# A change to a kernel

A Trainium2 kernel in Tile. Each change is traced through the code before it is run; then its result is given, and at the end why.

## The inputs

From the reference program:

~~~python
D_MODEL = 1024
BATCH = 1
SEQ = 512
DEPTH = 1
DEC_BATCH = 8
DEC_SEQ = 4
PAST_LEN = 1024
PAGE_SIZE = 128
SSM_HEADS = 8
SSM_HEAD_DIM = 64
D_SSM = SSM_HEADS * SSM_HEAD_DIM
SSM_GROUPS = 2
D_STATE = 64
CONV_W = 4
CONV_DIM = D_SSM + 2 * SSM_GROUPS * D_STATE
SSD_CHUNK = 128
NSA_HEADS = 8
NSA_KV_HEADS = 2
HEAD_DIM = 64
D_NSA = NSA_HEADS * HEAD_DIM
KV_DIM = NSA_KV_HEADS * HEAD_DIM
N_KV_PROJ = 6
CMP_STRIDE = 16
CMP_BLOCK = 2 * CMP_STRIDE
CMP_HIDDEN = 128
SEL_BLOCK = 64
SEL_TOP_N = 16
WINDOW = 512
Q_BLOCK = 64
N_BRANCH = 3
ROPE_THETA = 10000.0
D_FF = 2816
D_MIX = D_SSM + D_NSA
IN_SPLITS = (D_SSM, CONV_DIM, SSM_HEADS, D_NSA, N_KV_PROJ * KV_DIM, NSA_HEADS * N_BRANCH)
IN_OFFSETS = tuple(int(v) for v in np.cumsum(IN_SPLITS)[:-1])
D_IN = sum(IN_SPLITS)
ALPHA = (2.0 * DEPTH) ** 0.25
BETA = (8.0 * DEPTH) ** -0.25
LN_EPS = 1e-5
RMS_EPS = 1e-5
NEG_INF = -1e30
kernel_name = "hymba_ssd_nsa_macaron_deepnorm_step"
~~~

The reference program's inputs, by name, type and shape:

~~~text
x_prompt: float32 [1, 512, 1024]
x_sample: float32 [8, 4, 1024]
cache_k_cmp: float32 [1, 80, 128, 2, 64]
cache_v_cmp: float32 [1, 80, 128, 2, 64]
cache_k_slc: float32 [1, 80, 128, 2, 64]
cache_v_slc: float32 [1, 80, 128, 2, 64]
cache_k_win: float32 [1, 8, 512, 2, 64]
cache_v_win: float32 [1, 8, 512, 2, 64]
state_ssm: float32 [1, 8, 8, 64, 64]
state_conv: float32 [1, 8, 3, 768]
page_table: int32 [8, 8]
w_in: float32 [1, 1024, 2592]
b_gate: float32 [1, 24]
conv_w: float32 [1, 4, 768]
conv_b: float32 [1, 768]
dt_bias: float32 [1, 8]
a_log: float32 [1, 8]
d_skip: float32 [1, 8]
ssm_norm_w: float32 [1, 512]
cmp_k_w1: float32 [1, 32, 64, 128]
cmp_k_w2: float32 [1, 128, 64]
cmp_k_pe: float32 [1, 32, 64]
cmp_v_w1: float32 [1, 32, 64, 128]
cmp_v_w2: float32 [1, 128, 64]
cmp_v_pe: float32 [1, 32, 64]
w_out: float32 [1, 1024, 1024]
ln1_g: float32 [1, 1024]
ln1_b: float32 [1, 1024]
ln2_g: float32 [1, 1024]
ln2_b: float32 [1, 1024]
ln3_g: float32 [1, 1024]
ln3_b: float32 [1, 1024]
ffn1_w_gate: float32 [1, 1024, 2816]
ffn1_w_up: float32 [1, 1024, 2816]
ffn1_w_down: float32 [1, 2816, 1024]
ffn2_w_gate: float32 [1, 1024, 2816]
ffn2_w_up: float32 [1, 1024, 2816]
ffn2_w_down: float32 [1, 2816, 1024]
~~~

## The kernel

This version passes the check below. Parts that the changes do not touch are left out, as marked.

~~~python
# ... lines 1 to 6 stand in the diff
from concourse import mybir
from concourse._compat import with_exitstack
import concourse._compat as _compat
def _warn_once_fixed(msg, *args, **kwargs):
    kwargs.pop("level", None)
_compat.warn_once_per_call_stack = _warn_once_fixed
# ... lines 13 to 22 left out
OP = mybir.AluOpType
AX = mybir.AxisListType
HP, HS = 256, 16
HT = HP + HS
D, KD = 1024, 8
DFF, KF = 2816, 22
ALPHA = 2.0 ** 0.25
LN_EPS = 1e-5
# ... lines 31 to 33 left out
def _consts():
# ... lines 35 to 63 left out
    c["sel"] = sel.reshape(128, 256)
# ... lines 65 to 70 left out
    cum = np.zeros((128, 2, 128))
    for qd in range(2):
        for t in range(4):
            s = qd * 16 + b_of * 4 + t
# ... lines 75 to 80 stand in the diff
    half = 32
    inv = (10000.0 ** (-np.arange(half) / half)).astype(f)
    pos = np.zeros((2, HT))
# ... lines 84 to 86 left out
    ang = (pos.reshape(-1).astype(f)[None, :] * inv[p % 32][:, None]).astype(f)
# ... lines 88 to 99 left out
P_OFF = {}
_n = 0
for _k, _w in P_COLS:
    P_OFF[_k] = (_n, _n + _w)
    _n += _w
P_N = _n
# ... lines 106 to 116 left out
class Weights:
    def __init__(self, nc, pool, units, dma, ahead):
        self.nc, self.pool, self.units, self.dma, self.n = nc, pool, units, dma, 0
        self.raw, self.raws = [], None
        self.ahead = ahead
    def fetch(self, ap):
        _, nk, m = ap.shape
# ... lines 124 to 128 left out
    def get(self, pool=None):
        nc, ap = self.nc, self.units[self.n]
        hi, lo = ((pool or self.pool).tile([128, 8, 128], F32R, name=n, bufs=1 if pool else 3) for n in ("w_hi", "w_lo"))
        if isinstance(ap, str):
            self.n += 1
            _, nk, m = self.ahead.units[ap].shape
# ... lines 135 to 141 left out
        _, nk, m = ap.shape
# ... lines 143 to 145 left out
class Ahead:
    def __init__(self, nc, pool, units):
        self.nc, self.units = nc, units
        self.parts = {n: [pool.tile([128, 8, 128], F32, name=f"{p}_{n}") for p in ("high", "rest")] for n in units}
    def run(self, W, pool):
# ... lines 151 to 153 left out
        for i, n in enumerate(names):
            _, nk, m = self.units[n].shape
            hi = pool.tile([128, 8, 128], F32R, name="a_hi", bufs=2)
# ... lines 157 to 165 left out
def step_kernel(ctx, tc, I, O, stop=99):
    nc = tc.nc
    MUL, ADD, SUB, MAX = OP.mult, OP.add, OP.subtract, OP.max
    PS = bass.MemoryType.PSUM
    keep = ctx.enter_context(tc.tile_pool(name="keep", bufs=1))
    wpool = ctx.enter_context(tc.tile_pool(name="wpool", bufs=3))
    def f32(t):
        return t.bitcast(F32)
    def cst(tile_, k, eng=nc.sync, rows=128):
        a, b = C_OFF[k]
        eng.dma_start(tile_[:rows], I["cst"][:rows, a:b])
    def split(hi, lo, src):
        nc.scalar.activation(hi, src, AF.Copy)
        nc.vector.tensor_tensor(lo, src, f32(hi), op=SUB)
    def pcol(k):
        a, b = P_OFF[k]
        return par[:, a:b]
    par = keep.tile([128, P_N], F32, name="par")
    ident = keep.tile([128, 128], F32, name="ident")
    ones = keep.tile([128, 128], F32, name="ones")
    eps1 = keep.tile([128, 1], F32, name="eps1")
    eps4 = keep.tile([128, 1], F32, name="eps4")
    XH, XL = [None] * KD, [None] * KD
    def new_x(d):
        XH[d] = keep.tile([128, 2, HT + 2], F32R, name=f"XH{d}", tag=f"XH{d}")
        XL[d] = keep.tile([128, 2, HT + 2], F32R, name=f"XL{d}", tag=f"XL{d}")
# ... lines 192 to 221 left out
    ahead = Ahead(nc, ctx.enter_context(tc.tile_pool(name="rests", bufs=1, space=bass.MemoryType.DRAM)), named)
# ... lines 223 to 225 left out
    with tc.tile_pool(name="xload", bufs=1) as xp:
# ... lines 227 to 243 left out
    def gemm(ps, wt, rhs, nk, k0=0, start=True, stop=True, m=128):
        hi, lo = wt
        rh, rl = rhs
        for k in range(nk):
            b = start and k == 0
            e = stop and k == nk - 1
            nc.tensor.matmul(ps, hi[:, k, :m], rh(k0 + k), start=b, stop=False)
            nc.tensor.matmul(ps, hi[:, k, :m], rl(k0 + k), start=False, stop=False)
            nc.tensor.matmul(ps, lo[:, k, :m], rh(k0 + k), start=False, stop=e)
    def xcols(h, wide):
        n = HT + 2 if (wide and h == 0) else HT
        return (lambda k: XH[k][:, h, :n]), (lambda k: XL[k][:, h, :n]), n
    def padd(out, a, b):
        nc.gpsimd.tensor_tensor(out, a, b, op=ADD)
# ... lines 258 to 277 stand in the diff
                if self.to_x:
# ... lines 279 to 286 stand in the diff
                nc.vector.scalar_tensor_tensor(XL[d][:, h, :HT], s[:, h], self.g[:, d:d + 1],
                                               f32(XH[d])[:, h, :HT], op0=MUL, op1=SUB)
            else:
                nc.vector.tensor_scalar(self.y[d][:, h], s[:, h], self.g[:, d:d + 1], None, op0=MUL)
            for acc, v in ((self.accS, s), (self.accQ, q)):
                if last and not self.to_x:
                    self.rest.append(v[:, h.start])
                elif d == 0:
                    nc.vector.tensor_copy(acc[:, h], v[:, h])
# ... lines 296 to 311 stand in the diff
                    nc.tensor.matmul(ps, ones, r, start=False, stop=True)
                self.rest = []
                mq = pool.tile([128, 2, HT], F32, name="ln_mq", bufs=1)
                nc.scalar.activation(mq[:, 1], pm, AF.Square, scale=1.0 / D)
# ... lines 316 to 324 stand in the diff
            if h == 0:
                nc.vector.tensor_copy(cw, ps[:m, HT:HT + 2])
# ... lines 327 to 340 stand in the diff
            if pre is None:
                side = ahead.run(W, fp)
            else:
                W.raws = fp, 3
            with tc.tile_pool(name="ffn_g", bufs=1) as gp:
                for f in range(KF):
                    if f > 1:
                        next(side, None)
                    sg = {}
                    for which in range(2):
# ... lines 351 to 361 stand in the diff
                                src = gp.tile([128, HT], F32, name="fold_o", bufs=2)
                                pre.fold(ps, h, cw, src, gp)
                            if which == 0:
                                sg[h] = gp.tile([128, HT], F32, name="sg", bufs=3)
                                if pre is None:
                                    nc.scalar.activation(sg[h], src, AF.Silu)
                                else:
                                    nc.scalar.activation(sg[h], src, AF.Silu, bias=cw[:, 1:2])
                            else:
                                hf = gp.tile([128, HT], F32, name="hf", bufs=2)
                                if pre is None:
                                    nc.vector.tensor_tensor(hf, src, sg[h], op=MUL)
                                else:
                                    nc.vector.scalar_tensor_tensor(hf, src, cw[:, 1:2], sg[h], op0=ADD, op1=MUL)
                                split(hH[:, f, h], hL[:, f, h], hf)
            with tc.tile_pool(name="ffn_d", bufs=1) as dp:
                nrm = Norm(dp, *post, eps4, to_x=not last)
                tab = dp.tile([128, 1], F32, name="tab")
                nc.scalar.activation(tab, f32(hH)[:, KF - 1, 1, 0:1], AF.Sqrt, scale=0.0, bias=eps1)
                for d in range(KD):
                    for _ in range(3 if d == 0 else 2):
                        next(side, None)
                    t = dp.tile([128, 2, HT], F32, name="res", bufs=2)
# ... lines 385 to 392 stand in the diff
                             min(8, KF - 8 * i), 8 * i, start=i == 0, stop=i == 2)
                    def residual(h):
                        nc.vector.scalar_tensor_tensor(t[:, h], t[:, h], 2.0 * ALPHA, ps[h][:, :HT],
                                                       op0=MUL, op1=ADD)
                    if d < KD - 1:
                        for i in range(3):
                            for h in range(2):
                                down(i, h)
# ... lines 401 to 407 stand in the diff
                            for i in range(3):
                                down(i, h)
# ... lines 410 to 416 stand in the diff
                                    nc.scalar.activation(u, nrm.nmr[:, h], AF.Identity, scale=nrm.g[:, e:e + 1],
                                                         bias=nrm.b[:, e:e + 1])
                                    nc.vector.tensor_tensor(y, y, nrm.rstd[:, h], op=MUL)
                                    nc.vector.tensor_tensor(y, y, u, op=ADD)
                                    nc.sync.dma_start(O["y"][h, :, e], y)
# ... lines 422 to 428 stand in the diff
    def rope_swap(dst, src):
        for q in range(4):
            o, i = slice(q * 32, q * 32 + 32), slice((q ^ 1) * 32, (q ^ 1) * 32 + 32)
            if q % 2:
                nc.scalar.activation(dst[o], src[i], AF.Copy)
            else:
                nc.vector.tensor_copy(dst[o], src[i])
    def gelu2(x, pool, n):
        p = x.shape[0]
        a = pool.tile([128, n], F32, name="ge_a", bufs=1)
        nc.scalar.activation(a[:p], x, AF.Square)
        nc.vector.tensor_scalar(a[:p], a[:p], 0.044715, 1.0, op0=MUL, op1=ADD)
        nc.vector.tensor_tensor(a[:p], a[:p], x, op=MUL)
        nc.scalar.activation(a[:p], a[:p], AF.Tanh, scale=GELU_C)
        nc.vector.scalar_tensor_tensor(a[:p], a[:p], 1.0, x, op0=ADD, op1=MUL)
        return a
    def mix(n1):
        class S:
            pass
# ... lines 448 to 454 stand in the diff
            S.dta = mp.tile([128, 5, 8], F32, name="dta")
            S.qbd = mp.tile([128, 2, 4, 32], F32, name="qbd")
            S.newk = mp.tile([128, 2, 2, HS], F32, name="newk")
# ... lines 458 to 463 stand in the diff
            nc.vector.memset(S.zero, 0.0)
            nc.gpsimd.memset(S.qbd, 0.0)
            cst(S.triu, "triu")
            S.pages = pool(es, "pages")
            S.QS = pool(es, "mix_o").tile([128, 8, 2, HT], F32R, name="QS")
            S.oH, S.oL = (S.QS.rearrange("p (k i) h c -> p i k h c", i=2)[:, i] for i in range(2))
            S.vrow = mp.tile([128, 8], I32, name="vrow")
            vrf = mp.tile([128, 9], F32, name="vrf")
            nc.gpsimd.dma_start(S.vrow, I["ptabv"])
            cst(vrf[:, 8:9], "sub16")
# ... lines 474 to 476 left out
            with ExitStack() as ea:
# ... lines 478 to 487 left out
                nc.gpsimd.dma_start(S.mk[:, :, 0], I["cst"][:, slice(*C_OFF["mcmp"])].rearrange("p (a b) -> p a b", a=4))
                nc.gpsimd.dma_start(S.md, I["cst"][:, slice(*C_OFF["mdiag"])])
                cst(S.anyc, "anyc")
                nc.vector.tensor_copy(S.idb, ident)
                with ExitStack() as e:
                    ec, S.more = ExitStack(), None
                    steps = {"k": compress_sample(S, pool(ec, "mixk"), pp)}
                    with ExitStack() as e0:
                        kvq = proj_kvq(n1, S, pool(e0, "mixa"), pp)
                        for step in T0_ORDER:
# ... lines 498 to 503 stand in the diff
                        if step == "x" and "x" not in steps:
                            ec.close()
                            xp_ = pool(es, "mix_x")
                            S.xs = xp_.tile([128, 6, 512], F32, name="xs")
                            S.xq = xp_.tile([128, 6, 32], F32, name="xq")
                            steps.update(attend_sample(S, pool(es, "mixe"), pp))
                            steps["x"] = proj_x(n1, S, pool(e, "mixw"), pp)
                        next(steps[step])
                if stop <= 1.3:
                    return
            S.z = pool(es, "mix_z").tile([128, 4, 2, HT], F32, name="z")
            with ExitStack() as e:
                gp = pool(e, "mixc")
                steps.update(c=ssd_prompt(S, gp, pp), s=ssd_sample(S, gp, pp))
                for step in T2_ORDER:
                    if step in steps:
                        next(steps[step])
                    elif step[0] == "z":
                        proj_z(n1, S, gp, pp, int(step[1]))
                    else:
                        h = int(step[1])
                        if h == 0:
                            t = [S.pages.tile([128, 7, HT], F32R, name="m", tag="pg", bufs=3) for _ in range(3)]
# ... lines 527 to 533 stand in the diff
                            nc.scalar.activation(hi, S.z[:, k, h], AF.Identity, scale=nw)
                            nc.vector.scalar_tensor_tensor(lo, S.z[:, k, h], nw, f32(hi), op0=MUL, op1=SUB)
            if stop <= 1.5:
# ... lines 537 to 570 stand in the diff
            t = gp.tile([128, 2, HT], F32, name="pj_u", bufs=2)
            out = ((t[:m], slice(0, HT)),)
        elif len(out) == 1:
            t = out[0][0]
        else:
            t = gp.tile([128, 2, HT], F32, name="pj_t", bufs=1)
        base = gp.tile([128, 2, HT], F32, name="pj_b", bufs=1)
        cw = gp.tile([128, 2], F32, name="pj_cw", bufs=3)
        for h in range(2):
            ps = pp.tile([128, 512], F32, name="pj", tag=tag, bufs=bufs)
            rh, rl, n = xcols(h, True)
# ... lines 582 to 595 stand in the diff
        cst(cos.rearrange("p a b -> p (a b)"), "cos")
        cst(sin.rearrange("p a b -> p (a b)"), "sin")
        cT = [gp.tile([128, 8, 66], F32, name=f"cT{i}") for i in range(2)]
        for kv in range(2):
            pe = pcol("pe")[:, kv * 16:kv * 16 + 16].rearrange("p (a s) -> p s a", a=2)
            nc.vector.tensor_copy(cT[kv][:, :, 64:66], pe)
        cmp_ = compress_prompt(S, cT, gp, pp)
        def tile_(name):
            t = IN_TILES.index(name)
            u = proj(n1, gp, pp)
# ... lines 606 to 615 left out
            if name in ("kc", "vc"):
                c = cT[name == "vc"]
                for g in range(2):
                    for s2 in range(2):
                        src = v[g * 64:g * 64 + 64, :, :HP].rearrange("p h (n s t) -> p h n s t", n=16, s=8, t=2)
                        for h in range(2):
                            dst = c[s2 * 64:s2 * 64 + 64, :, g * 32 + h * 16:g * 32 + h * 16 + 16].rearrange("p s n -> p n s")
                            nc.scalar.activation(dst, src[:, h, :, :, s2], AF.Copy)
            elif name in ("ks", "kw"):
                br = int(name == "kw")
                nc.vector.tensor_copy(S.newk[:, :, br], v[:, :, HP:])
                for g in range(2):
                    r, o = slice(g * 64, g * 64 + 64), slice(64 - g * 64, 128 - g * 64)
                    hi, lo = (S.K[r, br, g, i].rearrange("p (h c) -> p h c", h=2) for i in range(2))
# ... lines 630 to 634 left out
                pt = pp.tile([128, 4, 2, 64], F32, name="tp", bufs=2)
# ... lines 636 to 638 left out
            else:
                i = int(name[1])
                for h2 in range(2):
# ... lines 642 to 648 left out
                    dst = S.qbd[g * 64:g * 64 + 64, :, :, g * 16:g * 16 + 16].rearrange(
                        "p h b (t r) -> p h b t r", r=4)
                    src = v[h2 * 64:h2 * 64 + 64, :, HP:].rearrange("p h (b t) -> p h b t", b=4)
# ... lines 652 to 663 left out
    def compress_prompt(S, cT, gp, pp):
        w2 = pcol("w2")
        for kv in range(2):
# ... lines 667 to 669 left out
            ps = pp.tile([128, 2, 128], F32, name="mm", bufs=2)
# ... lines 671 to 680 left out
            px = pp.tile([128, 512], F32, name="tp", bufs=2)
# ... lines 682 to 688 left out
            po = pp.tile([128, 512], F32, name="tp", bufs=2)
            if kv == 0:
# ... lines 691 to 693 left out
                for g in range(2):
                    src = kc[:, g * 32:g * 32 + 32]
                    for dup in range(2):
                        nc.scalar.activation(S.Kc[dup * 64:dup * 64 + 64, g, 0], src, AF.Copy)
                    lo_ = gp.tile([64, 32], F32R, name="cp_lo", bufs=2)
                    nc.vector.tensor_tensor(lo_, src, f32(S.Kc)[0:64, g, 0], op=SUB)
                    for dup in range(2):
                        nc.sync.dma_start(f32(S.Kc)[dup * 64:dup * 64 + 64, g, 1], f32(lo_))
            else:
                for g in range(2):
                    nc.tensor.matmul(po[0:32, g * 64:g * 64 + 64], ge[:, g * 32:g * 32 + 32], w2[:, 64:128],
                                     start=True, stop=True)
# ... lines 706 to 720 stand in the diff
        e = gp.tile([128, 5, 24], F32, name="dg_e")
        nc.vector.tensor_tensor(e, dg[:, :, 8:32], bg[:, None, :].to_broadcast([128, 5, 24]), op=ADD)
# ... lines 723 to 728 stand in the diff
        c = gp.tile([128, 5, 8], F32, name="sp_c")
        nc.vector.tensor_tensor(x, dg[:, :, 0:8], pcol("dtb")[:, None, :].to_broadcast([128, 5, 8]), op=ADD)
        nc.vector.tensor_scalar(b, x, -1.0, None, op0=MUL)
        nc.vector.tensor_tensor(a, x, b, op=MAX)
        nc.scalar.activation(a, a, AF.Exp, scale=-1.0)
        nc.vector.tensor_scalar(b, a, 2.0, None, op0=ADD)
        nc.vector.reciprocal(b, b)
# ... lines 736 to 744 left out
        nc.vector.tensor_tensor(S.dt, x, c, op=ADD)
# ... lines 746 to 786 left out
        proj(n1, gp, pp, ((z, slice(0, HT)),), tag="mm", bufs=2)
        e = gp.tile([128, 2, HT], F32, name="si_e", bufs=1)
        nc.scalar.activation(e, z, AF.Tanh, scale=0.5)
        nc.vector.scalar_tensor_tensor(z, e, 1.0, z, op0=ADD, op1=MUL)
    def attend_prompt(S, gp, pp):
        def bank():
            return pp.tile([128, 512], F32, name="sc", bufs=3)
        def turn():
            return pp.tile([128, 512], F32, name="tp", bufs=2)
# ... lines 796 to 840 left out
                    pv = pp.tile([128, 4, 128], F32, name="pv", bufs=1)
# ... lines 842 to 881 left out
            pt = pp.tile([128, 512], F32, name="sc", bufs=3)
# ... lines 883 to 887 left out
            pt = pp.tile([128, 512], F32, name="sc", bufs=3)
# ... lines 889 to 910 left out
                pe_ = pp.tile([128, 4, 128], F32, name="sc", bufs=3)
# ... lines 912 to 943 left out
    def ssd_sample(S, gp, pp):
# ... lines 945 to 957 left out
        pt = pp.tile([128, 512], F32, name="sc", bufs=3)
# ... lines 959 to 963 left out
        pt = pp.tile([128, 512], F32, name="sc", bufs=3)
# ... lines 965 to 980 left out
        sc = gp.tile([128, 2, 4], F32, name="sc_s")
# ... lines 982 to 1000 left out
        y = pp.tile([128, 4, 128], F32, name="pv", bufs=1)
# ... lines 1002 to 1012 left out
        for qd in range(2):
            yi = pp.tile([128, 4, 128], F32, name="pv", bufs=1)
# ... lines 1015 to 1023 left out
            pt = pp.tile([128, 512], F32, name="sc", bufs=3)
            for rh in range(2):
                nc.tensor.transpose(pt[:, rh * 128:rh * 128 + 128], yis[:, rh * 2:rh * 2 + 2], ident)
            for rh in range(2):
                for g in range(2):
                    src = pt[:, rh * 128:rh * 128 + 128].rearrange("p (b x) -> p b x", b=4)[:, :, g * 4:g * 4 + 4]
# ... lines 1030 to 1035 left out
        pt = pp.tile([128, 512], F32, name="sc", bufs=3)
# ... lines 1037 to 1040 left out
        for gr in range(4):
            if gr % 2 == 0:
                bx = gp.tile([32, 8, 64], F32, name="bx")
                nc.vector.tensor_tensor(bx, oneB[:, :, None].to_broadcast([32, 8, 64]),
                                        bs[:, gr // 2][:, None, :].to_broadcast([32, 8, 64]), op=MUL)
            u_ = pp.tile([128, 4, 128], F32, name="sc", bufs=3)
            nc.tensor.matmul(u_, xt[:, gr * 2:gr * 2 + 2], bx, start=True, stop=True)
            h0b = gp.tile([128, 8, 64], F32, name="h0b", tag="e", bufs=3)
            nc.sync.dma_start(h0b, I["h0b"][:, gr])
            pmul(h0b, h0b, ex[:, gr][:, :, None].to_broadcast([128, 8, 64]))
# ... lines 1051 to 1057 stand in the diff
        pm = pp.tile([128, 512], F32, name="sc", bufs=3)
        for k in (0, 2):
            sq = gp.tile([128, 2, HT], F32, name="rm_q", tag="si_e", bufs=1)
            nc.scalar.activation(sq, S.z[:, k:k + 2, h], AF.Square)
            for i in range(2):
                nc.tensor.matmul(pm[:, :HT], ones, sq[:, i], start=k + i == 0, stop=k + i == 3)
# ... lines 1064 to 1069 stand in the diff
        with ExitStack() as e:
            if len(last_page) > 8:
                e.enter_context(tc.issue_after(last_page[-5]))
            _, at = nc.values_load_multi_w_load_instructions(
                ptab[0:1, b * 8:b * 8 + 8], engines=(mybir.EngineType.SP,), min_val=0, max_val=NPAGE - 1,
                skip_runtime_bounds_check_because="the table holds numbers of the pool's pages")
        for i in range(8):
            d = nc.sync.dma_start(dst[:, i], src[bass.ds(at[i], 1)].rearrange("o p c -> p (o c)"))
# ... lines 1078 to 1090 left out
    def compress_sample(S, gp, pp):
        w2 = pcol("w2")
        units = []
        for pr in range(4):
# ... lines 1095 to 1098 left out
            for kv in range(2):
                if pr == 0:
                    units.append([W.get(), W.get(pool=S.more if kv else None)])
                wts = units[kv]
# ... lines 1103 to 1109 left out
                ps = pp.tile([128, 2, 2, 2, 64], F32, name="mm", bufs=2)
# ... lines 1111 to 1118 left out
                po = pp.tile([128, 512], F32, name="tp", bufs=2)
# ... lines 1120 to 1125 left out
                dst = S.vcS[:, pr] if kv else S.kcT[:, pr * 2:pr * 2 + 2].rearrange("p b c -> p (b c)")
                nc.scalar.activation(dst, po[:, :128], AF.Copy, scale=0.5)
                yield
        S.kwin = window(S, "kwin", 0)
        S.kslc = [selected(S, b) for b in (0, 2)]
        yield
    def attend_sample(S, gp, pp):
# ... lines 1133 to 1137 left out
        def quad(qd):
# ... lines 1139 to 1147 left out
                return pp.tile([128, 512], F32, name="tp", bufs=2)
# ... lines 1149 to 1157 left out
            ps = scores()
# ... lines 1159 to 1224 left out
                pt = pp.tile([128, 4, 128], F32, name="tp", bufs=2)
# ... lines 1226 to 1229 left out
            pt = pp.tile([128, 4, 128], F32, name="tp", bufs=2)
# ... lines 1231 to 1236 left out
            pt = pp.tile([128, 4, 128], F32, name="tp", bufs=2)
# ... lines 1238 to 1254 left out
            def blocks(bs, stop):
                for b in bs:
                    r, _, bb = rows(b)
# ... lines 1258 to 1271 left out
            pt = pp.tile([128, 4, 128], F32, name="tp", bufs=2)
            nc.tensor.transpose(pt[:, 0], os_, ident)
            o_ = gp.tile([128, 4, HS], F32, name="as_t", bufs=2)
            for h in range(8):
                g, r = h // 4, h % 4
                src = pt[g * 64:g * 64 + 64, 0].rearrange("p (b g t r) -> p b g t r", b=4, g=2, t=4)[:, :, g, :, r]
                dst = o_[(h % 2) * 64:(h % 2) * 64 + 64, h // 2].rearrange("p (b t) -> p b t", t=4)
                (nc.scalar.copy if h % 2 else nc.vector.tensor_copy)(dst, src)
            split(S.oH[:, :, qd, HP:], S.oL[:, :, qd, HP:], o_)
            yield
        return {"a": quad(0), "b": quad(1)}
# ... lines 1283 to 1289 stand in the diff
    return w.reshape(k // 128, 128, n // m, m).transpose(2, 1, 0, 3)
def _cols(a):
    return a.reshape(-1, 128).T
def _layout(x):
    import numpy as np
    o = {}
    xp, xsm = x["x_prompt"][0].T, x["x_sample"].reshape(32, D).T
    xt = np.concatenate([np.concatenate([xp[:, h * HP:h * HP + HP], xsm[:, h * HS:h * HS + HS]], 1)
                         for h in range(2)], 1)
    o["x"] = xt.reshape(KD, 128, 2, HT).transpose(2, 1, 0, 3)
    for n in "12":
        o["wg" + n] = _tiles(x[f"ffn{n}_w_gate"][0])
        o["wu" + n] = _tiles(x[f"ffn{n}_w_up"][0])
        o["wd" + n] = _tiles(x[f"ffn{n}_w_down"][0])
    w = x["w_in"][0]
    o["win"] = np.concatenate([_tiles(w[:, IN_COL[t]:IN_COL[t] + 128]) for t in IN_TILES], 0)
    o["wdg"] = _tiles(np.concatenate([w[:, 1280:1288], w[:, 2568:2592]], 1), 32)[0]
    o["wout"] = _tiles(x["w_out"][0])
    o["w1"] = np.stack([x[f"cmp_{n}_w1"][0][h * 16:h * 16 + 16].reshape(8, 128, 128).transpose(1, 0, 2)
                        for n in "kv" for h in range(2)])
    pe = np.concatenate([x[f"cmp_{n}_pe"][0].reshape(16, 128).T for n in "kv"], 1)
    par = dict(cw=x["conv_w"][0].reshape(4, 6, 128).transpose(2, 1, 0).reshape(128, 24), cb=_cols(x["conv_b"][0]),
               dsk=_cols(np.repeat(x["d_skip"][0], 64)), nw=_cols(x["ssm_norm_w"][0]), pe=pe,
# ... lines 1313 to 1318 stand in the diff
    o["cst"] = C_ARR
    p = np.stack([x[f"cache_{n}_cmp"][0].reshape(NPAGE, 8, 8, 2, _KV, _N) for n in "kv"], 1)
    o["cmp"] = p.transpose(0, 4, 6, 1, 3, 5, 2).reshape(NPAGE, 128, 256)
    o["kslc"] = x["cache_k_slc"][0].reshape(NPAGE, 128, 128).transpose(0, 2, 1)
    o["vslc"] = x["cache_v_slc"][0].reshape(NPAGE * 16, 1024)
    o["kwin"] = x["cache_k_win"][0].reshape(8, 512, 128).transpose(2, 0, 1)
    o["vwin"] = x["cache_v_win"][0].reshape(8, 4, 128, 128).transpose(2, 0, 1, 3).reshape(128, 8, 512)
    h0 = x["state_ssm"][0].reshape(8, 2, 2, 2, 64, 64)
    o["h0a"] = h0.transpose(1, 5, 0, 2, 3, 4).reshape(128, 8, 256)
    o["h0b"] = h0.transpose(3, 4, 1, 2, 0, 5).reshape(128, 4, 8, 64)
# ... lines 1329 to 1334 left out
def _unlay(o):
# ... lines 1336 to 1351 left out
    pm = o["pssm"].reshape(2, 64, 4, 64).transpose(0, 2, 3, 1)
    out.append(pm.reshape(1, 1, 8, 64, 64))
    sm = o["sssm"].reshape(2, 64, 2, 2, 8, 64).transpose(4, 2, 3, 0, 1, 5)
# ... lines 1355 to 1357 left out
    return tuple(np.ascontiguousarray(a) for a in out)
def kernel(**inputs):
# ... lines 1360 to 1363 left out
    I = {k: nc.dram_tensor(f"in_{k}", a.shape, mybir.dt.from_np(a.dtype), kind="ExternalInput").ap()
# ... lines 1365 to 1370 left out
~~~

## The check

Each version is built for the chip and then run in the instruction-level simulator with its race detector on. The run must end, and the outputs must be finite and agree with the reference within bounds. A version can fail by a data race, a semaphore race, a deadlock, NaN or inf, wrong values, a read of memory that it has not written, or a refusal by the build. The simulator fills memory that was never written with NaN and refuses most reads of bytes that still belong to an earlier tile. Tile gives a tile its slot at its first write; tiles of one tag take their slots in the order in which the code first writes them, while other ready work may be reordered; a deadlock over slots is found when the kernel is built. The race detector takes semaphore waits and drains, with what follows from them, as order. Queue order serves between TensorE's matmuls and transposes, except in the row-tile case below; on another engine it does not order a compute instruction's write after an earlier compute instruction's read, whatever the distance. It also counts as data races, when nothing orders them, two engines on one PSUM bank and 32-partition quadrant, reads included; two matmuls from different row tiles of one tiling mode into one bank and quadrant; and two Pool instructions in which different Q7 cores both read or both write the same 16 partitions, the cores being counted from each operand's start partition. A wait on an engine's compute instruction covers its earlier compute instructions. Most reads of SBUF or PSUM bytes last written under another tensor's name are refused, padding included.

## Change 1, to the kernel above

~~~diff
--- before.py
+++ after.py
@@ -1,6 +1,6 @@
 import math
 from contextlib import ExitStack
-from itertools import chain
+from itertools import chain, count
 import numpy as np
 import concourse.bass as bass
 import concourse.tile as tile
@@ -75,6 +75,8 @@
             cum[s, qd, p] = (t <= l32) & (g8 < 2)
     c["cumr"] = cum.reshape(128, 256)
     c["gm"] = np.repeat(g8[:, None] == np.arange(2)[None, :], 4, 1)
+    r32 = p[:, None] % 32
+    c["rs"] = np.concatenate([r32 < 3, (r32 >= 3) & (r32 < 6), r32 % 3 != 1, r32 % 3 == 1, r32 % 3 != 2, r32 % 3 == 2], 1)
     h8 = np.arange(8)
     c["rep"] = rows(h8[:, None] % 2 == p[None, :] // 64)
     c["hsel"] = rows(h8[:, None] // 2 == np.arange(4)[None, :])
@@ -258,20 +260,26 @@
     def pmul(out, a, b):
         nc.gpsimd.tensor_tensor(out, a, b, op=MUL)
     class Norm:
-        def __init__(self, pool, g, b, n, eps, to_x=True):
-            self.g, self.b, self.eps, self.to_x = g, b, eps, to_x
+        def __init__(self, pool, g, b, n, eps, to_x=True, sums=nc.gpsimd):
+            self.g, self.b, self.eps, self.to_x, self.sums = g, b, eps, to_x, sums
+            self.sd = self.eps_col = None
             self.n = n
             self.m0 = pool.tile([128, 2, HT], F32, name="ln_m0")
             self.accS = keep.tile([128, 2, HT], F32, name=f"accS{n}", tag="accS")
             self.accQ = keep.tile([128, 2, HT], F32, name=f"accQ{n}", tag="accQ")
             self.y, self.rest = [], []
             self.extra_done = False
-        def mean0(self, s, pool, psum, tag="st"):
+            if to_x:
+                a = P_OFF[f"g{n}"][0]
+                gb = par[:, a:a + 2 * KD].rearrange("p (i d) -> p i d", i=2)
+                self.gb = [pool.tile([128, 2, KD], F32R, name=f"ln_gb{i}") for i in range(2)]
+                split(*self.gb, gb)
+        def mean0(self, s, bank):
             for h in range(2):
-                pm = psum.tile([128, 512], F32, name="ln_ps", tag=tag, bufs=1 if tag == "pv" else 2)
+                pm = bank(0)
                 nc.tensor.matmul(pm[:, :HT], ones, s[:, h], start=True, stop=True)
                 nc.scalar.activation(self.m0[:, h], pm[:, :HT], AF.Copy, scale=1.0 / 128)
-        def tile(self, d, s, pool, h=slice(0, 2)):
+        def tile(self, d, s, pool, h=slice(0, 2), src=None):
             last = d == KD - 1
             q = pool.tile([128, 2, HT], F32, name="ln_q", bufs=2)
             if h.start == 0:
@@ -279,8 +287,12 @@
                     new_x(d)
                 else:
                     self.y.append(keep.tile([128, 2, HT], F32, name=f"y{d}", tag=f"XH{d}"))
-            eng = nc.vector if last else nc.gpsimd
-            nc.vector.tensor_tensor(s[:, h], s[:, h], self.m0[:, h], op=SUB)
+            eng = nc.vector if last else self.sums
+            if src is None:
+                nc.vector.tensor_tensor(s[:, h], s[:, h], self.m0[:, h], op=SUB)
+            else:
+                for i in range(h.start, h.stop):
+                    nc.vector.tensor_tensor(s[:, i], src[i], self.m0[:, i], op=SUB)
             nc.scalar.activation(q[:, h], s[:, h], AF.Square)
             if self.to_x:
                 nc.scalar.activation(XH[d][:, h, :HT], s[:, h], AF.Identity, scale=self.g[:, d:d + 1])
@@ -296,16 +308,14 @@
                 else:
                     eng.tensor_tensor(acc[:, h], v[:, h], acc[:, h], op=ADD)
             if self.to_x and h.start == 0:
-                for j, col in enumerate((self.g, self.b)):
-                    o = (slice(None), 0, slice(HT + j, HT + j + 1))
-                    nc.scalar.activation(XH[d][o], col[:, d:d + 1], AF.Copy)
-                    nc.vector.tensor_tensor(XL[d][o], col[:, d:d + 1], f32(XH[d])[o], op=SUB)
-        def stats(self, pool, psum, halves=(0, 1), tag="st"):
+                for t, part in zip((XH[d], XL[d]), self.gb):
+                    nc.scalar.activation(t[:, 0, HT:], part[:, :, d], AF.Copy)
+        def stats(self, pool, bank, halves=(0, 1)):
             if 0 in halves:
                 self.rstd = keep.tile([128, 2, HT], F32, name=f"rstd{self.n}", tag="rstd")
                 self.nmr = keep.tile([128, 2, HT], F32, name=f"nmr{self.n}", tag="nmr")
             for h in halves:
-                pm, pq = (psum.tile([128, 512], F32, name="ln_ps", tag=tag, bufs=2)[:, :HT] for _ in range(2))
+                pm, pq = (bank(i)[:, :HT] for i in range(2))
                 for ps, acc in ((pm, self.accS), (pq, self.accQ)):
                     nc.tensor.matmul(ps, ones, acc[:, h], start=True, stop=not self.rest)
                 for ps, r in zip((pm, pq), self.rest):
@@ -316,9 +326,14 @@
                 nc.scalar.activation(mq[:, 0], pm, AF.Copy, scale=1.0 / D)
                 v = pool.tile([128, 2, HT], F32, name="ln_v", bufs=1)
                 nc.vector.scalar_tensor_tensor(v[:, 0], pq, 1.0 / D, mq[:, 1], op0=MUL, op1=SUB)
-                nc.vector.tensor_scalar(v[:, 0], v[:, 0], 0.0, None, op0=MAX)
-                nc.scalar.activation(v[:, 1], v[:, 0], AF.Sqrt, bias=self.eps)
-                nc.vector.reciprocal(self.rstd[:, h], v[:, 1])
+                sd = v[:, 1] if self.sd is None else self.sd[:, h]
+                if self.eps_col is None:
+                    nc.vector.tensor_scalar(v[:, 0], v[:, 0], 0.0, None, op0=MAX)
+                    nc.scalar.activation(sd, v[:, 0], AF.Sqrt, bias=self.eps)
+                else:
+                    nc.vector.scalar_tensor_tensor(v[:, 0], v[:, 0], 0.0, self.eps_col[:, h], op0=MAX, op1=ADD)
+                    nc.scalar.activation(sd, v[:, 0], AF.Sqrt)
+                nc.vector.reciprocal(self.rstd[:, h], sd)
                 nc.vector.scalar_tensor_tensor(self.nmr[:, h], mq[:, 0], -1.0, self.rstd[:, h], op0=MUL, op1=MUL)
         def fold(self, ps, h, cw, out, pool):
             m = cw.shape[0]
@@ -327,14 +342,20 @@
             t = pool.tile([128, HT], F32, name="fold_t", bufs=2)
             nc.vector.tensor_tensor(t[:m], ps[:m, :HT], self.rstd[:m, h], op=MUL)
             nc.vector.scalar_tensor_tensor(out, self.nmr[:m, h], cw[:, 0:1], t[:m], op0=MUL, op1=ADD)
-        def value(self, d, out, pool, mul):
+        def value(self, d, out, pool):
             u = pool.tile([128, 2, HT], F32, name="val_u", bufs=2)
             nc.scalar.activation(u, self.nmr, AF.Identity, scale=self.g[:, d:d + 1], bias=self.b[:, d:d + 1])
             padd(out, f32(XH[d])[:, :, :HT], f32(XL[d])[:, :, :HT])
-            mul.tensor_tensor(out, out, self.rstd, op=MUL)
-            mul.tensor_tensor(out, out, u, op=ADD)
-    def ffn(pre, post, last):
-        with tc.tile_pool(name="ffn", bufs=1) as fp, tc.tile_pool(name="ffn_ps", bufs=1, space=PS) as pp:
+            pmul(out, out, self.rstd)
+            padd(out, out, u)
+    def ffn(pre, post, last, pp):
+        turn = count()
+        def mm_bank():
+            tag, bufs = (("sc", 3), ("mm", 2), ("mm", 2), ("sc", 3), ("sc", 3), ("tp", 2), ("tp", 2))[next(turn) % 7]
+            return pp.tile([128, 512], F32, name="mm", tag=tag, bufs=bufs)
+        def st_bank(i):
+            return mm_bank() if i else pp.tile([128, 512], F32, name="ln_ps", tag="pv", bufs=1)
+        with tc.tile_pool(name="ffn", bufs=1) as fp:
             hH = fp.tile([128, KF, 2, HT], F32R, name="hH")
             hL = fp.tile([128, KF, 2, HT], F32R, name="hL")
             side = iter(())
@@ -351,11 +372,11 @@
                         wt = W.get()
                         cw = gp.tile([128, 2], F32, name="cw", bufs=4)
                         for h in range(2):
-                            ps = pp.tile([128, 512], F32, name="mm", bufs=6)
+                            ps = mm_bank()
                             rh, rl, n = xcols(h, pre is not None)
                             gemm(ps[:, :n], wt, (rh, rl), KD)
                             if f == 0 and which == 0 and h == 0 and pre is not None:
-                                pre.stats(gp, pp)
+                                pre.stats(gp, st_bank)
                             if pre is None:
                                 src = ps[:, :HT]
                             else:
@@ -385,8 +406,8 @@
                     if pre is None:
                         padd(t, f32(XH[d])[:, :, :HT], f32(XL[d])[:, :, :HT])
                     else:
-                        pre.value(d, t, dp, nc.gpsimd)
-                    ps = [pp.tile([128, 512], F32, name="mm", bufs=6) for _ in range(2)]
+                        pre.value(d, t, dp)
+                    ps = [mm_bank() for _ in range(2)]
                     wts = [W.get() for _ in range(3)]
                     def down(i, h):
                         gemm(ps[h][:, :HT], wts[i], (lambda k: hH[:, k, h], lambda k: hL[:, k, h]),
@@ -401,7 +422,7 @@
                         for h in range(2):
                             residual(h)
                         if d == 0:
-                            nrm.mean0(t, dp, pp)
+                            nrm.mean0(t, st_bank)
                         nrm.tile(d, t, dp)
                     else:
                         for h in range(2):
@@ -410,7 +431,7 @@
                             residual(h)
                             nrm.tile(d, t, dp, slice(h, h + 1))
                             if last:
-                                nrm.stats(dp, pp, (h,))
+                                nrm.stats(dp, st_bank, (h,))
                                 for e in range(KD):
                                     u = dp.tile([128, HT], F32, name="fin_u", bufs=6)
                                     y = nrm.y[e][:, h]
@@ -422,7 +443,8 @@
             return nrm
     ptab = keep.tile([1, 64], I32, name="ptab")
     nc.gpsimd.dma_start(ptab, bass.AP(tensor=I["ptab"].tensor, offset=I["ptab"].offset, ap=[[64, 1], [1, 64]]))
-    n1 = ffn(None, (pcol("g1"), pcol("b1"), 1), False)
+    pp_all = ctx.enter_context(tc.tile_pool(name="psum", bufs=1, space=PS))
+    n1 = ffn(None, (pcol("g1"), pcol("b1"), 1), False, pp_all)
     raw1.close()
     if stop <= 1:
         return
@@ -448,7 +470,7 @@
         def pool(es, name, **kw):
             return es.enter_context(tc.tile_pool(name=name, bufs=1, **kw))
         with ExitStack() as es:
-            pp = pool(es, "mix_ps", space=PS)
+            pp = pp_all
             mp = pool(es, "mix")
             S.G = mp.tile([128, 5, 24], F32, name="G")
             S.dt = mp.tile([128, 5, 8], F32, name="dt")
@@ -458,6 +480,10 @@
             S.vcat = mp.tile([128, 2, 2, HS], F32, name="vcat")
             S.peb = mp.tile([128, 2], F32, name="peb")
             S.zero = mp.tile([128, 1], F32, name="zero")
+            n1.sd = keep.tile([128, 2, HT], F32, name="sd")
+            S.add, S.gb = mp.tile([128, 2, HT], F32R, name="add"), mp.tile([128, 2, 128], F32R, name="gb")
+            S.idr = mp.tile([128, 128], F32R, name="idr")
+            nc.scalar.activation(S.idr, ident, AF.Copy)
             S.kcT = mp.tile([128, 8, 64], F32, name="kcT")
             S.vcS = mp.tile([128, 4, 128], F32, name="vcS")
             S.triu = mp.tile([128, 128], F32, name="triu")
@@ -498,6 +524,8 @@
                             next(steps.get(step, kvq))
                     if stop <= 1.2:
                         return
+                    with ExitStack() as e0:
+                        residual_rows(n1, S, pool(e0, "mixg"))
                     steps["p"] = attend_prompt(S, pool(e, "mixb", side="right"), pp)
                     S.more = pool(ec, "mixr", side="right")
                     for step in T1_ORDER:
@@ -527,7 +555,7 @@
                             parts = [[[t[n // 7][:, n % 7] for n in range(q * 4, q * 4 + 4)] +
                                       [o[:, k, q // 2] for k in range(4)] for o, q in ((S.oH, i), (S.oL, i + 1))]
                                      for i in (0, 2)]
-                        ssd_norm(S, h, gp, pp)
+                        ssd_norm(S, h, n1.sd, gp, pp)
                         for k in range(4):
                             hi, lo = parts[h][0][k], parts[h][1][k]
                             nw = pcol("nw")[:, k:k + 1]
@@ -537,34 +565,57 @@
                 return
             with ExitStack() as e:
                 gp = pool(e, "mixf")
-                n2 = Norm(gp, pcol("g2"), pcol("b2"), 2, eps1)
+                n2 = Norm(gp, pcol("g2"), pcol("b2"), 2, eps1, sums=nc.vector)
+                n2.eps_col = n1.sd
+                nc.scalar.activation(n1.sd, n1.sd, AF.Square, scale=math.sqrt(LN_EPS) / ALPHA)
                 acc, wts = {}, {}
                 def attention(d):
                     wts[d] = W.get()
                     tag, bufs = (("mm", 2), ("tp", 2), ("sc", 3))[d % 3]
                     acc[d] = [pp.tile([128, 512], F32, name="acc", tag=tag, bufs=bufs) for h in range(2)]
+                    r = slice(d % 4 * 32, d % 4 * 32 + 32)
                     for h in range(2):
-                        gemm(acc[d][h][:, :HT], [w[:, 4:] for w in wts[d]],
-                             [lambda k, f=f: f[k + 4] for f in parts[h]], 4, stop=False)
+                        ps = acc[d][h][:, :HT]
+                        for i, x in enumerate((XH, XL)):
+                            nc.tensor.matmul(ps, S.idr, x[d][:, h, :HT], start=i == 0, stop=False)
+                        nc.tensor.matmul(ps, S.gb[r, d // 4], S.add[r, h], start=False, stop=False)
+                        gemm(ps, [w[:, 4:] for w in wts[d]],
+                             [lambda k, f=f: f[k + 4] for f in parts[h]], 4, start=False, stop=False)
                 for d in range(3):
                     attention(d)
                 for d in range(KD):
-                    t = gp.tile([128, 2, HT], F32, name="res0", bufs=4)
-                    n1.value(d, t, gp, nc.gpsimd if d % 2 else nc.vector)
-                    s = gp.tile([128, 2, HT], F32, name="res", bufs=2)
+                    last = d == KD - 1
                     for h in range(2):
-                        ps = acc[d][h][:, :HT]
-                        gemm(ps, wts[d], [f.__getitem__ for f in parts[h]], 4, start=False)
-                        nc.vector.scalar_tensor_tensor(s[:, h], t[:, h], ALPHA, ps, op0=MUL, op1=ADD)
-                        if d == KD - 1:
-                            n2.tile(d, s, gp, slice(h, h + 1))
-                    if d == 0:
-                        n2.mean0(s, gp, pp, "pv")
-                    if d < KD - 1:
-                        n2.tile(d, s, gp)
-                    if d + 3 < KD:
-                        attention(d + 3)
+                        gemm(acc[d][h][:, :HT], wts[d], [f.__getitem__ for f in parts[h]], 4, start=False)
+                        if d == 0:
+                            s0 = gp.tile([128, 2, HT], F32, name="res", bufs=2)
+                            nc.scalar.activation(s0[:, h], acc[d][h][:, :HT], AF.Copy)
+                            continue
+                        if d == 1 and h == 1:
+                            n2.mean0(s0, lambda i: pp.tile([128, 512], F32, name="ln_ps", tag="pv", bufs=1))
+                            n2.tile(0, s0, gp)
+                        if h == 0:
+                            s = gp.tile([128, 2, HT], F32, name="res", bufs=2)
+                        if h == 1 or last:
+                            n2.tile(d, s, gp, slice(h, h + 1) if last else slice(0, 2), [a[:, :HT] for a in acc[d]])
+                    if 1 <= d < KD - 2:
+                        attention(d + 2)
         return n2
+    def residual_rows(n1, S, gp):
+        rs = gp.tile([128, 6], F32, name="rs")
+        cst(rs, "rs")
+        gb = gp.tile([128, 2, 128], F32, name="rs_gb")
+        nc.sync.dma_start(gb, I["gb"])
+        t = gp.tile([128, 2, HT], F32, name="rs_t")
+        nc.scalar.activation(t, n1.nmr, AF.Identity, scale=rs[:, 0:1], bias=rs[:, 1:2])
+        nc.vector.tensor_tensor(t, t, n1.sd, op=MUL)
+        for i, (src, dst) in enumerate(((t, S.add), (gb, S.gb))):
+            hi = gp.tile([128, 2, src.shape[2]], F32R, name=f"rs_hi{i}")
+            nc.scalar.activation(hi, src, AF.Copy)
+            nc.vector.tensor_tensor(src, src, f32(hi), op=SUB)
+            a, b = (rs[:, 2 + 2 * i + j:3 + 2 * i + j] for j in range(2))
+            nc.vector.tensor_scalar(src, src, b, None, op0=MUL)
+            nc.vector.scalar_tensor_tensor(dst, f32(hi), a, src, op0=MUL, op1=ADD)
     def proj(n1, gp, pp, out=None, m=128, tag="sc", bufs=3):
         wt = W.get()
         if out is None:
@@ -582,14 +633,14 @@
             gemm(ps[:m, :n], wt, (rh, rl), KD, m=m)
             if not n1.extra_done:
                 n1.extra_done = True
-                n1.stats(gp, pp, tag="tp")
+                n1.stats(gp, lambda i: pp.tile([128, 512], F32, name="ln_ps", tag="tp", bufs=2))
             if h == 0:
                 nc.vector.tensor_copy(cw[:m], ps[:m, HT:HT + 2])
                 nc.gpsimd.tensor_scalar(base[:m], n1.nmr[:m], cw[:m, 0:1], cw[:m, 1:2], op0=MUL, op1=ADD)
             nc.vector.tensor_tensor(t[:m, h], ps[:m, :HT], n1.rstd[:m, h], op=MUL)
         for o, c in out:
             nc.vector.tensor_tensor(o, t[:m, :, c], base[:m, :, c], op=ADD)
-        return out[0][0]
+        return t
     def proj_kvq(n1, S, gp, pp):
         cos = gp.tile([128, 2, HT], F32, name="cos")
         sin = gp.tile([128, 2, HT], F32, name="sin")
@@ -706,15 +757,16 @@
                 nc.scalar.activation(S.Vc, po[0:32, 0:128].rearrange("p (g d) -> p g d", g=2), AF.Copy, scale=0.5)
             yield
     def proj_gates(n1, S, gp, pp):
-        dgT = proj(n1, gp, pp, m=32)
-        dg = gp.tile([128, 5, 32], F32, name="dg")
+        dgT = proj(n1, gp, pp, m=32)[:33]
+        nc.scalar.activation(dgT[32:33], n1.sd[32:33], AF.Copy, scale=1.0 / ALPHA)
+        dg = gp.tile([128, 5, 33], F32, name="dg")
         nc.gpsimd.memset(dg, 0.0)
-        pt = pp.tile([128, 5, 32], F32, name="tp", bufs=2)
+        pt = pp.tile([128, 5, 33], F32, name="tp", bufs=2)
         for j in range(4):
-            nc.tensor.transpose(pt[:, j], dgT[:, j // 2, (j % 2) * 128:(j % 2) * 128 + 128], ident[:32, :32])
-        smp = gp.tile([32, 32], F32, name="dg_s")
+            nc.tensor.transpose(pt[:, j], dgT[:, j // 2, (j % 2) * 128:(j % 2) * 128 + 128], ident[:33, :33])
+        smp = gp.tile([33, 32], F32, name="dg_s")
         nc.vector.tensor_copy(smp.rearrange("p (h c) -> p h c", h=2), dgT[:, :, HP:])
-        nc.tensor.transpose(pt[:32, 4], smp, ident[:32, :32])
+        nc.tensor.transpose(pt[:32, 4], smp, ident[:33, :33])
         nc.vector.tensor_copy(dg[:, 0:4], pt[:, 0:4])
         nc.vector.tensor_copy(dg[:32, 4], pt[:32, 4])
         bg = pcol("bgate")
@@ -723,6 +775,7 @@
         nc.scalar.activation(e, e, AF.Exp, scale=-1.0)
         nc.vector.tensor_scalar(e, e, 1.0, None, op0=ADD)
         nc.vector.reciprocal(S.G, e)
+        nc.vector.tensor_tensor(S.G, S.G, dg[:, :, 32:33].to_broadcast([128, 5, 24]), op=MUL)
         x = gp.tile([128, 5, 8], F32, name="sp_x")
         a = gp.tile([128, 5, 8], F32, name="sp_a")
         b = gp.tile([128, 5, 8], F32, name="sp_b")
@@ -1051,7 +1104,7 @@
             nc.vector.tensor_tensor(h0b, h0b, u_.rearrange("p a (b n) -> p (a b) n", b=2), op=ADD)
             nc.sync.dma_start(O["sssm"][:, gr], h0b)
             yield
-    def ssd_norm(S, h, gp, pp):
+    def ssd_norm(S, h, sd, gp, pp):
         zp, zs = S.z[:, :, h, :HP], S.z[:, :, h, HP:]
         nc.vector.tensor_tensor(zp, zp, S.xs[:, 0:4, h * HP:h * HP + HP], op=MUL)
         nc.vector.tensor_tensor(zs, zs, S.xq[:, 0:4, h * HS:h * HS + HS], op=MUL)
@@ -1064,6 +1117,7 @@
         sm = gp.tile([128, HT], F32, name="rm_s", bufs=1)
         nc.scalar.activation(sm, pm[:, :HT], AF.Sqrt, scale=1.0 / 512, bias=eps4)
         nc.vector.reciprocal(sm, sm)
+        nc.vector.scalar_tensor_tensor(sm, sm, 1.0 / ALPHA, sd[:, h], op0=MUL, op1=MUL)
         nc.vector.tensor_tensor(S.z[:, :, h], S.z[:, :, h], sm[:, None, :].to_broadcast([128, 4, HT]), op=MUL)
     last_page = []
     def pages(dst, src, b):
@@ -1283,7 +1337,7 @@
     n2 = mix(n1)
     if stop <= 2:
         return
-    ffn(n2, (pcol("g3"), pcol("b3"), 3), True)
+    ffn(n2, (pcol("g3"), pcol("b3"), 3), True, pp_all)
 _KV, _N = 2, 64
 def _tiles(w, m=128):
     k, n = w.shape
@@ -1313,6 +1367,10 @@
                w2=np.concatenate([x["cmp_k_w2"][0], x["cmp_v_w2"][0]], 1))
     for n in "123":
         par["g" + n], par["b" + n] = _cols(x[f"ln{n}_g"][0]), _cols(x[f"ln{n}_b"][0])
+    gb = np.zeros((4, 32, 2, 128), np.float32)
+    for i, n in enumerate("gb"):
+        gb[:, 3 * i:3 * i + 3] = x[f"ln1_{n}"][0].reshape(2, 4, 128).transpose(1, 0, 2)[:, None]
+    o["gb"] = gb.reshape(128, 2, 128)
     for n, s in (("bgate", "b_gate"), ("dtb", "dt_bias"), ("alog", "a_log")):
         par[n] = np.broadcast_to(x[s][0][None, :], (128, x[s].shape[1]))
     o["par"] = np.concatenate([par[k] for k, _ in P_COLS], 1)
~~~

### Trace

1. Hunks in the diff's order:
- Import of `count`.
- Constant `c["rs"]`, 128 by 6.
- `Norm`: new `sums`, `sd`, `eps_col` and `self.gb` (two [128,2,8] F32R tiles when `to_x`). `mean0` and `stats` take a bank function, and `tile` takes an optional PSUM `src`.
- `stats`: the root goes to `self.sd[:, h]` when set, and the epsilon may come from `eps_col`.
- `value`: the last two operations go to Pool.
- `ffn`: PSUM tags `sc` 3, `mm` 2, `tp` 2, `pv` 1 from one shared pool.
- `mix`: uses that pool and adds `n1.sd`, `S.add`, `S.gb`, `S.idr`.
- Call of `residual_rows` in pool `mixg`, and `ssd_norm` takes `n1.sd`.
- Output projection: residual by matmul into `acc`, a `res` tile `s0` for d = 0, and PSUM sources for the rest.
- `proj` returns `t`. `proj_gates` carries a 33rd row, and S.G is multiplied by it.
- `_layout` adds `o["gb"]`, [128,2,128].

2. `rs` and `residual_rows`. Row r32 = 0..2 gives scale 1 and bias 0, so `t` is nmr, then nmr·sd. Rows 3..5 give scale 0 and bias 1, so `t` is sd. The remaining rows give 0. For `S.add`, columns 2 and 3 pick hi for r32%3 = 0 and 2, and lo for 1. For `S.gb`, columns 4 and 5 pick hi for 0 and 1, and lo for 2. The three rows therefore give hi·hi, lo·hi and hi·lo. On the host, `gb[q, 3i+j, i2]` is `ln1` block 4·i2+q. The kernel reads `S.gb[r, d // 4]` with r at 32·(d%4), so d = 5 gives q = 1, i2 = 1, block 5. This agrees.

3. Algebra of the scaled residual. The n1 value is X·rstd + nmr·g + b, with X = XH+XL. Multiplied by sd = 1/rstd it is X + nmr·sd·g + sd·b, which is what the identity matmuls and the row matmul add. The branch outputs must carry sd/ALPHA. The gates get it by `scale=1.0 / ALPHA` on row 32 and the multiplication into S.G. The SSM gets it by `1.0 / ALPHA, sd[:, h]` in `ssd_norm`. Epsilon becomes (sd·sqrt(LN_EPS)/ALPHA)², matching `AF.Square, scale=math.sqrt(LN_EPS) / ALPHA`. The in-place square comes after the printed uses of the old sd in `proj_gates`, `residual_rows` and `ssd_norm`. Values close.

4. Who writes `n1.sd` before `proj_gates` reads it? `n1.sd` is set at the head of `mix`, before any `proj`. The first `proj` runs `n1.stats`, whose default halves are 0 and 1, so `AF.Sqrt` writes both `self.sd[:, h]`. The reads follow in program order and Tile tracks them. Closed.

5. `proj_gates` shapes. With m = 32, `t` is a full [128,2,HT] tile, and `[:33]` takes rows 0..31 from `t[:m]` and row 32 from the ScalarE copy of 2 by 272 values. The transposes use K = 33 with `ident[:33, :33]` and write 33 columns. `pt` is 5·33·4 = 660 bytes, one bank. `smp` has all 33 rows copied. `dg` is zeroed before the partial copy of slot 4, so the rows 32..127 there read 0. Closed.

6. PSUM totals. `sc` 3 + `mm` 2 + `tp` 2 + `pv` 1 = 8 banks, the whole of PSUM by the Trainium skill's PSUM page. The `mm_bank` cycle for turns 0..6 is sc, mm, mm, sc, sc, tp, tp, with bufs that match the other uses. `st_bank(0)` is pv and `st_bank(1)` takes a turn. At `pre.stats` the first gate bank is held, and one pv and one mm bank are taken. Neither needs that held bank. Closed.

7. Row tiles. `nc.tensor.matmul(ps, S.gb[r, d // 4], S.add[r, h], ...)` is a 32-row tile at 0, 32, 64 or 96. Each acc bank gets only one such tile, between full-array matmuls, so two different row tiles of one tiling mode do not meet inside one accumulation. When acc[3] takes the `mm` banks of acc[0], acc[0] has been evacuated by ScalarE and its release is waited on. Only the first identity matmul has start=True, so the bits are cleared once per group. Closed.

8. Output loop by hand, d = 0. The lines are `for h in range(2):`, then `gemm(...)`, then `if d == 0:` with `s0 = gp.tile([128, 2, HT], F32, name="res", bufs=2)`, then `nc.scalar.activation(s0[:, h], acc[d][h][:, :HT], AF.Copy)`, then `continue`.
- h = 0: a first tile, call it A, is made and A[:, 0] is written (272 fp32, 1088 bytes per partition).
- h = 1: the same branch runs `gp.tile` again. A second tile B is made, `s0` is rebound to B, and B[:, 1] is written.
- After the trip: A has half 0 and nobody refers to it. B has half 1 only.

9. Does anything fill B[:, 0] before a read? Next trip d = 1. At h = 0, `s` is a new `res` tile and nothing touches `s0`. At h = 1, `n2.mean0(s0, ...)` runs first. Inside, for h = 0, `nc.tensor.matmul(pm[:, :HT], ones, s[:, h], start=True, stop=True)` reads B[:, 0]. The only printed write to B so far is `s0[:, 1]`. `bufs=2` gives A and B separate slots while both are live. Even if B were to land in A's slot, those bytes were last written under A's name, and such a read is refused.

10. Could the allocation be conditional on h? It is not: the neighbouring `s` has `if h == 0:` directly above its `gp.tile`, but the `s0` line has only `if d == 0`. The indentation places it inside the h loop. B[:, 0] is therefore read unwritten on every schedule. Then `n2.tile(0, s0, gp)` subtracts in place over both halves, reading B[:, 0] again.

11. Slots for the rest of `res`. d = 1's tile is first written in `n2.tile(1, s, ...)`. A has no reader and is already released, so it needs no wait on B. No slot cycle forms here.

12. Remaining accesses. At d = 1..6 `tile` reads `src[i]` from PSUM with `m0` from SBUF, one PSUM input, which is legal. At d = 7 `h.start` = 0 and then 1, so only one half is read per call, and that half's gemm is done. `attention(d + 2)` for d = 1..5 covers 3..7. `eng = self.sums` is VectorE. `self.gb` reads adjacent g and b columns of `par`; the list P_COLS is left out, so that adjacency is not settled here.

13. Weighing. Gates, scaling, banks and row tiles hold. The certain fault is the second `s0` tile: its half 0 is never written and `mean0` feeds it to a TensorE matmul. The bytes are either never-written fill or belong to an earlier tile (A, or one from a closed pool), so a read of unwritten or foreign memory is met first. NaN in m0 would be only a later consequence. The forecast is a refusal for that read.

Verdict before the run: it reads memory that it has not written, or goes out of bounds (chance of passing: 3 in 100).

### Result

The version read memory that it had not written, or went out of bounds.

~~~text
RuntimeError: Attempt to read data for sbuf tensor res_9992 (id: 1034) accessed memory that's potentially conflicting with
  - td_9601 (line 930, id: 993)
~~~

## Trying a fix

Steps 8 to 10 found this fault. `res_9992` (id 1034) is likely step 8's tile B; `td_9601` (line 930, id 993), a left-out name, likely the earlier owner of the unwritten half's bytes. The repair makes one `s0` tile for both halves, as `s` already has.

~~~diff
--- before.py
+++ after.py
@@ -589,5 +589,6 @@
                         gemm(acc[d][h][:, :HT], wts[d], [f.__getitem__ for f in parts[h]], 4, start=False)
                         if d == 0:
-                            s0 = gp.tile([128, 2, HT], F32, name="res", bufs=2)
+                            if h == 0:
+                                s0 = gp.tile([128, 2, HT], F32, name="res", bufs=2)
                             nc.scalar.activation(s0[:, h], acc[d][h][:, :HT], AF.Copy)
                             continue
~~~

Both ScalarE copies now fill one tile before `mean0` and `n2.tile(0, s0, gp)` read it. One `res` tile fewer is made, so two slots still serve: the tile for d = 2 waits only for the d = 0 reads, which precede it. No space is added. What remains is a fault hidden behind the stop, in the later output projection, the second `ffn` or the unsettled `par` adjacency; the scaling algebra closes, so passing is likely. Chance of passing: 83 in 100.

The patched version passed the check.

The pass confirms that one `s0` tile filled by both copies removes the refusal, in the simulator only, as the patched version was not run on a chip. The patch cures the fault and gives up nothing of the change: the PSUM sources and the matmul residual stay. That `td_9601` is the earlier owner of the unwritten half rests on left-out lines and stays likely. Another place to mend is the head of the `d == 0` trip, before the h loop.

## Why change 1 failed

The deciding rule is the check's: most reads of bytes last written under another tensor's name are refused, this one among them.

Before the change, `s = gp.tile([128, 2, HT], F32, name="res", bufs=2)` stood above `for h in range(2):`, so each d had one tile and both halves were written before a whole-tile read.

On a chip the code alone shows harm: stale bytes enter `m0` and the d = 0 column's residual, giving wrong outputs (not run).

The trace in hindsight. The forecast was right, by the real cause. Step 8 decided it by unrolling d = 0 over h; steps 9 and 10 closed the two escapes, a later write and a conditional allocation.

Step 6 counts only one half of `pre.stats`, which runs for both: each half takes the `pv` bank in turn and one more `mm` bank, turns 1 and 2, so both `mm` banks are taken. Its conclusion stands, as neither half needs the held `sc` bank.

Recounted: 5·33·4 = 660 bytes, 272·4 = 1088 bytes, 3+2+2+1 = 8 banks.

Step 12 left the order of `P_COLS` open, as it is not printed. The failing run does not settle it, but the patched version's pass bears the adjacency out, as it keeps that view and its outputs agree with the reference.

To carry over. When a tile allocation is moved inside a loop whose trips each fill one part of it, and a later read spans those parts, check that one tile serves all those trips; otherwise the name is rebound and that read meets a part with no writer.
